# A change to a kernel

A Trainium2 kernel in raw Bass. Each change is traced through the code before it is run; then its result is given, and at the end why.

## The inputs

From the reference program:

~~~python
D_MODEL = 1024
BATCH = 1
SEQ = 256
DEPTH = 2
N_MEM = 256
HEAD_DIM = 64
MIX_WIDTH = D_MODEL
MEM_HEADS = 4
MEM_WIDTH = MEM_HEADS * HEAD_DIM
MAIN_WIDTH = MIX_WIDTH - MEM_WIDTH
SB_HEADS = MAIN_WIDTH // HEAD_DIM
CONV_WIDTH = 3
D_FF = -(-8 * D_MODEL // (3 * 256)) * 256
N_A_LAYERS = DEPTH // 2
N_B_LAYERS = DEPTH - N_A_LAYERS
BLOCK_Q = 128
EPS = 1e-6
DEPTH_2 = 1
GRID_W = 64
CTX_LEN = 256
N_MOD = 6
SGU_WIDTH = 1024
SGU_CHUNK = 128
SGU_GROUPS = 8
SGU_GROUP_DIM = SGU_WIDTH // SGU_GROUPS
GLA_HEADS = 4
GLA_KEY_DIM = D_MODEL // 2
GLA_VAL_DIM = D_MODEL
GLA_HEAD_K = GLA_KEY_DIM // GLA_HEADS
GLA_HEAD_V = GLA_VAL_DIM // GLA_HEADS
GLA_RANK = 16
GLA_GATE_NORMALIZER = 16.0
GLA_CHUNK = 64
D_FF_2 = 2816
CONV_K = 3
IN_SPLITS = (SGU_WIDTH, SGU_WIDTH, GLA_KEY_DIM, GLA_VAL_DIM, D_MODEL, D_MODEL, GLA_KEY_DIM, GLA_VAL_DIM, 2 * GLA_RANK)
D_IN = sum(IN_SPLITS)
OFF_KVG = sum(IN_SPLITS[:6])
_drawn_inputs = setup_inputs
def setup_inputs(seed=0):
    out = dict(first_inputs(seed))
    for name, value in second_inputs(seed + 1).items():
        if name != "x":
            out[name + "_2"] = value
    return out
def setup_inputs(seed=0):
    import zlib
    import numpy as np
    out = dict(_drawn_inputs(seed))
    spreads = {}
    factors = {'kv_norm': 17.176,
     'ffn_norm': 3.302,
     'mem_norm': 8.0,
     'final_norm': 2.761,
     'ctx_2': 3.027,
     'c_ctx_2': 4.365,
     'b_ada_2': 5.273,
     'sgu_ln_g_2': 26.73,
     'sgu_ln_b_2': 200.0,
     'sgu_b_2': 13.506,
     'gla_w2_2': 3.039,
     'gla_b2_2': 8.0,
     'gla_norm_g_2': 15.176,
     'ffn_conv_b_2': 64.0,
     'norm2_g_2': 5.302}
    for name, (base, spread) in spreads.items():
        noise = np.random.default_rng([zlib.crc32(name.encode()), seed]).standard_normal(out[name].shape)
        drawn = base * np.exp(spread * noise) if base else spread * noise
        out[name] = __import__('jax').numpy.asarray(drawn.astype(out[name].dtype))
    for name, factor in factors.items():
        out[name] = (out[name] * factor).astype(out[name].dtype)
    return out
~~~

## The kernel

This version passes the check below. Parts that the changes do not touch are left out, as marked.

~~~python
from contextlib import ExitStack
from itertools import chain
import numpy as np
import concourse.bass as bass
from concourse import mybir
P = 128
D = 1024
KC = D // P
T = 256
TT = T // P
FF = 2816
FC = FF // P
HD = 64
# ... lines 14 to 17 left out
NMOD = 48
GH = 4
GCH = 64
# ... lines 21 to 26 stand in the diff
F32 = mybir.dt.float32
F32R = mybir.dt.float32r
U32 = mybir.dt.uint32
# ... lines 30 to 39 left out
AT, N_SLOTS = {}, 0
for _name, _n in STAGES:
    AT[_name] = N_SLOTS
# ... lines 43 to 61 left out
def bank_of(n):
    first, cycle = max((AT[stage], cycle) for stage, cycle in BANK_CYCLES.items() if AT[stage] <= n)
    return cycle[(n - first) % len(cycle)]
# ... lines 65 to 75 left out
VEC_AT, VEC_N = {}, 0
# ... lines 77 to 99 left out
        self.nc, self.ctx, self.table = nc, ctx, table
# ... lines 101 to 106 left out
    def mark(self, name, *index, by=1):
        sem = SEMAPHORE.get(name, name)
        self.count[sem] = self.count.get(sem, 0) + by
        assert (name, *index) not in self.value, (name, index)
        self.value[(name, *index)] = self.count[sem]
        return self.sem(name), by
    def past(self, name, *index):
        return self.sem(name), self.table[(name, *index)] if self.table else 1
class Pace:
    def __init__(self):
        self.at = 1
# ... lines 118 to 127 left out
class Side:
    def __init__(self, *tasks):
        self.tasks = list(tasks)
    def step(self, times=1):
        for _ in range(times):
            while self.tasks:
                if next(self.tasks[0], "end") != "end":
                    break
                self.tasks.pop(0)
    def finish(self):
        while self.tasks:
            self.step()
def lo_by(n):
    return "lo_pool" if n % 2 and n >= AT["ffn2"] + RING else "lo_dve"
def norm_low(tag, k):
    return ("norm_lo_dve", tag, k)
# ... lines 144 to 146 left out
def build(nc, table, stream, vec, xT, memT, ctxT, c_rows, sq_consts, masks, scan_mask, sgu_bc, sgu_wT, gla_w2, out):
    pe, act, dve, pool, sp = nc.tensor, nc.scalar, nc.vector, nc.gpsimd, nc.sync
    with ExitStack() as ctx:
        def sb(name, shape, dt=F32):
            return ctx.enter_context(nc.sbuf_tensor(name, shape, dt))
        signals = Signals(nc, ctx, table)
        mark, past = signals.mark, signals.past
# ... lines 154 to 160 left out
        RS = sb("RS", [P, 2, T])
        G = [(sb(f"G_hi{i}", [P, T], F32R), sb(f"G_lo{i}", [P, T], F32R)) for i in range(2)]
        GF = sb("GF", [P, T])
        consts = sb("consts", [P, 3 * P])
        mask_sb = sb("mask_sb", [P, 3, P], U32)
        scan_m = sb("scan_m", [P, T])
        V = sb("V", [P, VEC_N])
        MOD = sb("MOD", [P, NMOD, 2])
        GS = sb("GS", [P, 3, KC])
        CROW = sb("CROW", [P, D])
# ... lines 171 to 180 stand in the diff
        def area(at, *shape):
            n = int(np.prod(shape))
            assert at + n <= 24832
            v = ARENA[:, at:at + n]
# ... lines 185 to 189 left out
        PS = ctx.enter_context(nc.psum_tensor("PS", [P, 8, 512], F32))
# ... lines 191 to 214 left out
        VB = [area(12288, TT, D), area(2048, TT, D)]
        QB, QD = area(1024, GH, T), area(14336, 2, GH, T)
# ... lines 217 to 223 stand in the diff
        KDT = SQ[:].rearrange("p c (a t) -> p (c a) t", a=2)
        RS4 = QD[:, 0]
        DEC = small[:, 32:64].rearrange("p (d h n) -> p d h n", d=2, h=GH)
        IMGS = area(0, 2, ROWS + 2, COLS + 2)
# ... lines 228 to 234 stand in the diff
        SH1, SC1, G1, SH2, SC2, G2 = (lambda c, b=0, k=k: MOD[:, 8 * k + c, b:b + 1] for k in range(6))
        def state(m, i):
            return ST[m][:, i] if m < GN - 1 else ST_LAST[i]
# ... lines 238 to 254 left out
        def sync_program():
# ... lines 256 to 258 left out
            for i, (kind, n) in enumerate(LOADS):
# ... lines 260 to 266 left out
                if (kind, n) == ("slot", AT["a_c"]):
                    sp.dma_start(CROW[:], c_rows[:, 0]).then_inc(*mark("c_in", 0, by=16))
# ... lines 269 to 274 left out
            for half in range(2):
                cs = slice(4 * half, 4 * half + 4)
                sp.wait_ge(*past("final", 4 * half + 3))
                sp.dma_start(out[:, cs], OUT[:, cs]).then_inc(*mark("stored", half, by=16))
            sp.wait_ge(*past("stored", 1))
        def pe_program():
# ... lines 281 to 321 left out
            def project(stage, count, h, release, side=None, ready=None, steps=1, order=range(KC)):
                assert n == AT[stage], (stage, n)
                for i in range(count):
                    b = bank_of(n)
                    claim(b)
                    tall(PS[:, b, 0:T], h, ready if i == 0 else None, order=order)
                    emptied[b] = [release(i)]
                    if side:
                        side.step(steps)
# ... lines 331 to 430 left out
            def ffn(l, tail=None):
                gate_up(l, 0, [("h_lo", l, k) for k in range(KC)], within=lambda: residual_sum(l))
                gate_up(l, 1)
                for j in range(2, FC):
                    beside = tail if j >= FC - 6 else None
                    gate_up(l, j, side=beside)
                    down(l, j - 2)
                    if beside:
                        beside.step()
                down(l, FC - 2)
                down(l, FC - 1)
# ... lines 442 to 486 left out
            def block1_end():
# ... lines 488 to 491 left out
                for k in range(KC):
                    if k % 2 == 0:
                        pe.wait_ge(*past("sq", "final", k // 2))
                    row = 32 * (k % 4)
                    last = mm(PS[row:row + 32, 4, 0:T], PAIR[:, k], SQ[:, k], k < 4, k >= 4)
                last.then_inc(*mark("quarters", "final"))
                yield from pace.to(6)
                pe.wait_ge(*past("quartered", "final"))
                for i in range(2):
                    last = mm(PS[:, 4 + i, 0:T], HALVES[:, i], RS[:, 0])
                last.then_inc(*mark("sum", "final"))
                emptied[4] = [("rs_ln", "final")]
                emptied[5] = [("norm_square",)]
            def log_decays(s, pace):
# ... lines 506 to 516 stand in the diff
            def transpose_kd(s, kd, pace, steps):
                for d in range(2):
                    yield from pace.to(steps[d])
# ... lines 520 to 631 left out
            def launch_norms():
# ... lines 633 to 639 left out
                pe.wait_ge(*past("rs", "mem0"))
# ... lines 641 to 670 left out
            side = Side(memory_attention(1), both(stick_schedule(stick_group, lambda: kept), stick_outputs()))
            project("b_q", MC, H, lambda i: ("q", i), side, None, 2)
            kv_ready = [norm_low("kv", k) for k in range(KC)]
            for i in range(MC):
                b = bank_of(n)
                claim(b)
                tall(PS[:, b, 0:T], Y, kv_ready if i == 0 else None)
                emptied[b] = [("k", i)]
                kept += 1
# ... lines 680 to 686 stand in the diff
            project("w_o1", KC, H, lambda i: ("added", 1, i), None, y_ready, order=(0, 1, 2, 3, 6, 7, 4, 5))
            ffn(1)
            side = Side(block1_end())
            side.step()
            project_tokens("ctx_v0", 512, CX, (0, 1), ("vb", 0, 0), side, 2)
# ... lines 692 to 698 stand in the diff
            project_tokens("v1", 512, H2, (2, 3), ("vb", 1, 1), side)
            side.finish()
            side = Side(linear_attention())
            project("u", KC, H2, lambda i: ("u", i), side)
            project_tokens("vs0", 512, H2, (0, 1), ("vsb", 0), side)
            project_tokens("vs1", 512, H2, (2, 3), ("vsb", 1), side)
            project("r", KC, H2, lambda i: ("r", i), side)
            project("ga", KC, H2, lambda i: ("ga", i), side)
# ... lines 707 to 730 left out
        def act_program():
# ... lines 732 to 734 left out
            def fill():
                nonlocal n
                if n >= N_SLOTS:
                    return
                at = raw_of("slot", n)
                act.wait_ge(*past(f"loaded{at}", "slot", n))
                if n >= RING:
                    act.wait_ge(*past("used", n - RING))
                act.activation(w_hi[n % RING][:], raw[at][:], ACT.Copy).then_inc(*mark("hi", n))
                n += 1
            def squares(tag, src, ready, at=SQ):
                for c in range(0, KC, 2):
                    if ready:
                        act.wait_ge(*past(*ready[c // 2]))
                    act.activation(at[:, c:c + 2], src[:, c:c + 2], ACT.Square).then_inc(*mark("sq", tag, c // 2))
            def power(tag, dst, src, scale, ready):
                act.wait_ge(*past(*ready))
                act.activation(dst, src, ACT.Ln, bias=EPS_COL, scale=scale).then_inc(*mark("rs_ln", tag))
                act.wait_ge(*past("rs_ln", tag))
                act.activation(dst, dst, ACT.Exp, scale=-0.5).then_inc(*mark("rs", tag))
            def copy_quarters(tag, b=4):
                act.wait_ge(*past("quarters", tag))
                act.activation(RS_OF[tag], PS[:, b, 0:T], ACT.Copy).then_inc(*mark("quartered", tag))
# ... lines 758 to 762 left out
            def norm_his(tag, dst, shift=None, via=SQ):
                for c in range(KC + 1):
                    if c:
                        k = c - 1
                        act.wait_ge(*past("norm", tag, k))
                        if shift is None:
                            act.activation(dst[0][:, k], via[:, k], ACT.Copy).then_inc(*mark("norm_hi", tag, k))
                        else:
                            act.activation(dst[0][:, k], via[:, k], ACT.Identity,
                                           bias=shift(k)).then_inc(*mark("norm_hi", tag, k))
# ... lines 773 to 784 left out
            def project(stage, count, evac, side=None, steps=1, then=None):
                for i in range(count):
                    evac(i, AT[stage] + i)
                    if then and i == count - 1:
                        then(i)
                    fill()
                    if then and i != count - 1:
                        then(i)
                    if side:
                        side.step(steps)
            def copied(dst, name, *index):
                def evac(i, s):
                    act.wait_ge(*past("used", s))
                    act.activation(dst[:, i], PS[:, bank_of(s), 0:T], ACT.Copy).then_inc(*mark(name, *index, i))
                return evac
# ... lines 800 to 806 stand in the diff
            def project_tokens(stage, width, dst, banks, name, index, side, steps=1):
                parts = KC * width // D
                for part in range(parts):
                    if part == parts - 1:
                        act.wait_ge(*past("used", AT[stage] + part))
                        act.activation(dst, PS[:, banks[0]:banks[1] + 1, 0:width],
                                       ACT.Copy).then_inc(*mark(name, *index))
                    fill()
                    side.step(steps)
            def memory_attention(l):
# ... lines 817 to 819 left out
                for h in range(MEMH):
# ... lines 821 to 824 left out
                    for t in range(TT):
                        i = 2 * h + t
                        act.activation(EX[:, i], PS[:, bs[h], t * T:(t + 1) * T], ACT.Exp, bias=nmx[:, i:i + 1],
                                       scale=HD ** -0.5, accum_out=sm[:, i:i + 1]).then_inc(*mark("ma_exp", l, i))
                for h in range(MEMH):
# ... lines 830 to 832 left out
                    act.activation(PT[:, h], PS[:, bs[h]], ACT.Copy).then_inc(*mark("ma_pt", l, h))
                for c in range(2):
                    yield from pace.to(10 + l + c)
                    act.wait_ge(*past("ma_out", l, c))
                    act.activation(Y_MEM[l][0][:, MC + c], PS[:, 4 + c, 0:T],
                                   ACT.Copy).then_inc(*mark("ma_hi", l, c))
                yield from pace.to(12 + l)
            def residual_square(l, into=None, g=None):
                def then(i):
                    act.wait_ge(*past("added", l, i))
                    act.activation(SQ[:, i], X[:, i], ACT.Square).then_inc(*mark("res_sq", l, i))
                    if into is not None:
                        act.activation(into[0][:, i], X[:, i], ACT.Copy, scale=g(i)).then_inc(*mark("h_hi", l, i))
                return then
            def hidden(l, j):
# ... lines 848 to 850 left out
                act.activation(G[j % 2][0][:], up_product(j), ACT.Copy).then_inc(*mark("g_hi", l, j))
            def context_silu():
                act.wait_ge(*past("c_in", 1))
                act.activation(CROW[:], CROW[:], ACT.Silu).then_inc(*mark("c_silu", 0))
                act.activation(CTX_ROW, CTX_ROW, ACT.Silu).then_inc(*mark("c_silu", 1))
            def ffn(l, tail=None):
                for j in range(FC):
                    beside = tail if j >= FC - 6 else None
                    act.wait_ge(*past("gate", l, j))
                    act.activation(GF[:], GF[:], ACT.Silu).then_inc(*mark("silu", l, j))
                    if j == 0:
                        hidden(l, j)
                    fill()
                    if beside:
                        beside.step()
                    fill()
                    if j == 0 and l == 0:
                        context_silu()
                    if beside:
                        beside.step()
                    if j:
                        hidden(l, j)
                    if j > 1:
                        fill()
                    if beside:
                        beside.step()
                fill()
            def stick_group(g):
# ... lines 879 to 883 left out
                act.activation(LN[:, hs], PS[:, 4:6, 0:NB], ACT.Abs, scale=HD ** -0.5).then_inc(*mark("z_abs", g))
                act.wait_ge(*past("z_abs", g))
                act.activation(LN[:, hs], LN[:, hs], ACT.Exp, scale=-1.0).then_inc(*mark("z_exp", g))
                act.wait_ge(*past("z_exp", g))
                act.activation(LN[:, hs], LN[:, hs], ACT.Ln, bias=1.0).then_inc(*mark("softplus", g))
                yield from nothing(3)
                act.wait_ge(*past("log_a", g))
                act.activation(ZS[:, hs], ZS[:, hs], ACT.Exp).then_inc(*mark("a", g))
                yield
            def stick_outputs():
                pace = Pace()
                for c in range(1, MC, 2):
                    yield from pace.to(14 + c)
                    act.wait_ge(*past("so", c))
                    act.activation(H[0][:, c - 1:c + 1], PS[:, 2 + c // 2].rearrange("p (c t) -> p c t", c=2),
                                   ACT.Copy).then_inc(*mark("so_hi", c // 2))
            def context_rms():
# ... lines 901 to 907 left out
                inverse_rms("ctx", b=5)
            def block1_end():
                pace = Pace()
                squares("final", X, [("x_add", 1, c) for c in range(KC // 2)])
                yield from pace.to(4)
                act.wait_ge(*past("quarters", "final"))
# ... lines 914 to 924 stand in the diff
                act.wait_ge(*past("rs_ln", "norm1"))
# ... lines 926 to 931 stand in the diff
                    act.wait_ge(*past("decay_z", s, d))
                    for hh in range(GH):
                        act.activation(tmp[:, d, hh], PS[:, 4 + 2 * d + hh // 2, (hh % 2) * T:(hh % 2 + 1) * T],
                                       ACT.Abs, bias=gain("gla_b2", d * GH + hh)).then_inc(*mark("decay_abs", s, d, hh))
                    act.wait_ge(*past("decay_abs", s, d, GH - 1))
                    act.activation(tmp[:, d], tmp[:, d], ACT.Exp, scale=-1.0).then_inc(*mark("decay_exp", s, d))
                    act.wait_ge(*past("decay_exp", s, d))
                    act.activation(tmp[:, d], tmp[:, d], ACT.Ln, bias=1.0).then_inc(*mark("decay_ln", s, d))
            def kept_decay(s, d, kd):
                act.wait_ge(*past("decay_left", s, d))
                act.activation(kd[:, d], kd[:, d], ACT.Exp, scale=1.0 / 16).then_inc(*mark("kd_exp", s, d))
            def transposed_kd(s, pace, steps):
                for d in range(2):
                    yield from pace.to(steps[d])
                    act.wait_ge(*past("kd_turned", s, d))
                    act.activation(KDT[:, 8 * d:8 * d + 8],
                                   PS[:, 4 + 2 * d:6 + 2 * d].rearrange("p b (i t) -> p (b i) t", i=4),
                                   ACT.Copy).then_inc(*mark("kdt", s, d))
            def context_states():
# ... lines 951 to 956 left out
                for i in range(2):
                    yield from pace.to(16 + i)
                    act.wait_ge(*past("ctx_state", i))
                    act.activation(ST[0][:, 4 * i:4 * i + 4],
                                   PS[:, 4 + 2 * i:6 + 2 * i].rearrange("p b (i v) -> p (b i) v", i=2),
                                   ACT.Copy).then_inc(*mark("st0", i))
# ... lines 963 to 974 left out
            def spatial_high(c):
                act.wait_ge(*past("sg_gated", c // 2))
                act.activation(Y2[0][:, c - 1:c + 1], UB[:, c - 1:c + 1], ACT.Copy).then_inc(*mark("sg_hi", c // 2))
            def linear_attention():
                pace = Pace()
                yield from log_decays(1, KI, pace)
                for d in range(2):
                    yield from pace.to(5 + 3 * d)
                    act.wait_ge(*past("scan", 1, d, GH - 1))
                    act.activation(QD[:, d], LA[:, d], ACT.Exp, scale=1.0 / 16).then_inc(*mark("q_exp", d))
                    act.activation(KI[:, d], LA[:, d], ACT.Exp, scale=-1.0 / 16).then_inc(*mark("k_exp", d))
# ... lines 986 to 988 left out
                    act.activation(DEC[:, d].rearrange("p h n -> p (h n)"), b4[:, :, e], ACT.Exp,
                                   scale=1.0 / 16).then_inc(*mark("dec", d))
# ... lines 991 to 1028 left out
            for half in range(2):
                act.wait_ge(*past(f"mem_half{half}"))
                for k in range(4 * half, 4 * half + 4):
                    act.activation(Y[0][:, k], MEM[:, k], ACT.Copy,
                                   scale=gain("mem_norm", k)).then_inc(*mark("norm_hi", "mem0", k))
# ... lines 1034 to 1049 left out
            act.wait_ge(*past("used", AT["mem_v0"] + 1))
            act.wait_ge(*past("rs_cols"))
            for t in range(TT):
                act.activation(VM[0][:, t], PS[:, 6 + t, 0:256], ACT.Copy,
                               scale=RS_COLS[:, t:t + 1]).then_inc(*mark("vm0", t))
            fill()
            def conv_first(i):
                act.wait_ge(*past("cu", i))
                act.activation(CV[:, i], CU[:, i, 0:T], ACT.Copy,
                               scale=gain("conv", i)).then_inc(*mark("conv0", i))
            def gated_hi(i):
                act.wait_ge(*past("gated", i))
                act.activation(Y[0][:, i], CV[:, i], ACT.Copy).then_inc(*mark("gated_hi", i))
# ... lines 1063 to 1098 left out
            project("ctx_lr", 1, keep_lr(0), side)
            project("ctx_k", GH, copied(KB[0], "kb", 0), side)
            side.finish()
            act.wait_ge(*past("so", MC - 1))
            act.dma_start(SB, sgu_bc).then_inc(*mark("late_in", 0, by=16))
            act.dma_start(WS, sgu_wT).then_inc(*mark("late_in", 1, by=16))
# ... lines 1105 to 1111 stand in the diff
            fill()
            project_tokens("ctx_v0", 512, VB[0][:, :, 0:512], (0, 1), "vb", (0, 0), side, 2)
            project_tokens("ctx_v1", 512, VB[0][:, :, 512:1024], (2, 3), "vb", (0, 1), side, 2)
            side.finish()
            side = Side(context_states())
            project("lr", 1, keep_lr(1), side)
# ... lines 1118 to 1131 left out
            def merged_hi(i):
                act.wait_ge(*past("merged", i))
                act.activation(Y2[0][:, i], GB[:, i], ACT.Copy).then_inc(*mark("merged_hi", i))
# ... lines 1135 to 1139 left out
            def conv_gate(j):
# ... lines 1141 to 1144 left out
                act.activation(IMGS[:, j % 2, 1:ROWS + 1, 1:COLS + 1], img, ACT.Copy).then_inc(*mark("img", j))
                act.activation(conv_sum(j), img, ACT.Identity, bias=gain("fconv_b", j),
                               scale=gain("fconv", j + 4 * FC)).then_inc(*mark("conv_mid", j))
# ... lines 1148 to 1170 left out
        def dve_program():
            n = 0
            def fill():
                nonlocal n
                if n < N_SLOTS and lo_by(n) == "lo_dve":
                    dve.wait_ge(*past("hi", n))
                    dve.tensor_tensor(w_lo[n % RING][:], raw[raw_of("slot", n)][:], w_hi[n % RING][:],
                                      ALU.subtract).then_inc(*mark("lo_dve", n))
                for a in MODS_AFTER.get(n, ()):
                    modulation(a)
                n += 1
            def modulation(a):
                at = raw_of("mod", a)
# ... lines 1184 to 1196 left out
                if a % KC == KC - 1:
                    k, both = a // KC, 2 if a < CTX_MODS else 1
                    group, at = slice(KC * k, KC * k + KC), VEC_AT["b_ada"] + KC * k
# ... lines 1200 to 1236 left out
            def ahead(count, side, steps=1):
                for _ in range(count):
                    side.step(steps)
                    fill()
            def project(stage, count, evac, side=None, then=None):
                for i in range(count):
                    evac(i, AT[stage] + i)
                    if then and i == count - 1:
                        then(i)
                    fill()
                    if then and i != count - 1:
                        then(i)
                    if side:
                        side.step()
# ... lines 1251 to 1298 left out
            def ffn(l, tail=None):
                dve.wait_ge(*past("rs", f"res{l}"))
                for j in range(FC):
                    side = tail if j >= FC - 6 else None
                    p = j % 2
                    dve.wait_ge(*past("used", gate_slot(l, j)))
                    if j:
                        dve.wait_ge(*past("hidden", l, j - 1))
                    dve.tensor_tensor(GF[:], PS[:, 2 * p, 0:T], RS[:, 0], ALU.mult).then_inc(*mark("gate", l, j))
                    if j:
                        fill()
                    if side:
                        side.step()
                    dve.wait_ge(*past("used", up_slot(l, j)))
                    dve.wait_ge(*past("silu_rs", l, j))
                    dve.tensor_tensor(up_product(j), PS[:, 2 * p + 1, 0:T], GF[:],
                                      ALU.mult).then_inc(*mark("hidden", l, j))
                    if j:
                        fill()
                    if side:
                        side.step()
                    hidden_low(l, j)
                    if j == 0:
                        fill()
                        fill()
                    if j > 1:
                        fill()
                    if side:
                        side.step()
                fill()
            def add_down(l, scale=None):
                for b in range(KC // 2):
# ... lines 1331 to 1334 left out
                    two = slice(2 * b, 2 * b + 2)
# ... lines 1336 to 1374 left out
            def stick_outputs():
                pace = Pace()
                for c in range(1, MC, 2):
                    yield from pace.to(14 + c)
                    dve.wait_ge(*past("so_hi", c // 2))
                    dve.tensor_tensor(H[1][:, c - 1:c + 1], PS[:, 2 + c // 2].rearrange("p (c t) -> p c t", c=2),
                                      H[0][:, c - 1:c + 1], ALU.subtract).then_inc(*mark("so_lo", c // 2))
            def scaled_gain(i, k, b, name):
# ... lines 1383 to 1388 stand in the diff
                yield from norms("kv", X, lambda c: gain("kv", c), ("mix1", RS[:, 0]), Y)
            def memory_norm():
                dve.wait_ge(*past("mem_in"))
                yield from norms("mem1", MEM, lambda c: gain("mem_norm", c), ("mem0", RS[:, 1]), Y,
                                 via=MEM)
            def context_norm():
                dve.wait_ge(*past("mod", 1))
                scaled_gain(0, 1, 1, "norm1")
                scaled_gain(1, 1, 0, "norm1")
                dve.wait_ge(*past("gs", 1))
                f = VEC_AT["final"]
                dve.tensor_tensor(GS[:, 1], GS[:, 1], V[:, f:f + KC], ALU.mult).then_inc(*mark("gs_final"))
                yield from norms("ctx", CTX, lambda c: GS[:, 0, c:c + 1], ("ctx", RS_OF["ctx"]), CX,
                                 lambda c: SH1(c, 1), CTX)
            def pair_weights():
                f = VEC_AT["final"]
# ... lines 1405 to 1410 stand in the diff
            def block1_end():
                pace = Pace()
                add_down(1)
                yield from pace.to(6)
                dve.wait_ge(*past("sum", "final"))
                dve.wait_ge(*past("rs_square", "final"))
                dve.tensor_tensor(RS[:, 1], PS[:, 5, 0:T], RS[:, 1], ALU.mult).then_inc(*mark("norm_square"))
                dve.wait_ge(*past("rs", "norm1"))
                dve.tensor_tensor(RS[:, 1], RS[:, 0], RS[:, 1], ALU.mult).then_inc(*mark("rs_both"))
# ... lines 1420 to 1424 left out
            def block1_output():
                dve.wait_ge(*past("norm_lo_dve", "norm1", KC - 1))
                for c in range(KC):
                    dve.scalar_tensor_tensor(X[:, c], X[:, c], gain("final", c), RS[:, 0], ALU.mult,
                                             ALU.mult).then_inc(*mark("x_final", c))
                    if c % 2:
                        yield
            def log_decays(s, tmp, pace, steps):
# ... lines 1433 to 1440 left out
                for d in range(2):
# ... lines 1442 to 1444 left out
                    dve.tensor_tensor(tmp[:, d], LA[:, d], tmp[:, d], ALU.subtract).then_inc(*mark("decay", s, d))
                    yield from pace.to(steps[d] + 1)
                    dve.wait_ge(*past("decay", s, d))
                    for hh in range(GH):
                        first = scan_m[:] if s else ONES[:, 0:1].to_broadcast([P, T])
                        src, dst = tmp[:, d, hh], LA[:, d, hh]
                        if d:
                            src, dst = src[:, ::-1], dst[:, ::-1]
# ... lines 1453 to 1461 left out
            def context_states():
                pace = Pace()
                dve.wait_ge(*past("norm_hi", "norm1", KC - 1))
# ... lines 1465 to 1490 left out
            def vs_units():
                mv = small[:, 24:28].rearrange("p (t a) -> p t a", t=2)
                dve.wait_ge(*past("rs", "sgu"))
# ... lines 1494 to 1496 left out
            def spatial_gated(c):
                two = slice(c - 1, c + 1)
# ... lines 1499 to 1508 left out
            def spatial_low(c):
                two = slice(c - 1, c + 1)
                dve.wait_ge(*past("sg_hi", c // 2))
                dve.tensor_tensor(Y2[1][:, two], UB[:, two], Y2[0][:, two],
                                  ALU.subtract).then_inc(*mark("sg_lo", c // 2))
# ... lines 1514 to 1524 left out
            def kept_decay(d):
# ... lines 1526 to 1529 left out
                dve.tensor_tensor(k4, b4[:, :, e:e + 1].to_broadcast([P, GH * GN, GCH]), b4,
                                  ALU.subtract).then_inc(*mark("decay_left", 1, d))
# ... lines 1532 to 1539 left out
            def kept_scores(d):
                dve.wait_ge(*past("sc_zero"))
                dve.wait_ge(*past("scores", d))
                dve.copy_predicated(SCF[:, d], mask_sb[:, 1 + d].unsqueeze(1).to_broadcast([P, 8, P]),
                                    PS[:, 4 + 2 * d:6 + 2 * d].rearrange("p b (i c) -> p (b i) c",
                                                                         i=4)).then_inc(*mark("sc", d))
            def silu_r(c):
                dve.wait_ge(*past("sig_r"))
                dve.scalar_tensor_tensor(RB[:, c], RB[:, c], gain("gla_g", c), GB[:, c], ALU.mult,
# ... lines 1549 to 1555 stand in the diff
                decayed_keys(1, 0, KD)
                yield from pace.to(9)
                decayed_queries(0)
# ... lines 1559 to 1598 left out
                for hh in range(GH):
                    yield from pace.to(37 + hh + hh // 2)
                    two = slice(2 * hh, 2 * hh + 2)
# ... lines 1602 to 1607 left out
            def ob_low(hh):
                two = slice(2 * hh, 2 * hh + 2)
                dve.wait_ge(*past("ob_hi", hh))
                dve.tensor_tensor(H2[1][:, two], SQ[:, two], H2[0][:, two],
                                  ALU.subtract).then_inc(*mark("ob_lo", hh))
            dve.memset(EPS_COL, EPS).then_inc(*mark("init", 0))
# ... lines 1614 to 1621 left out
            for c in range(0, KC, 2):
                dve.tensor_tensor(SQ[:, c:c + 2], MEM[:, c:c + 2], MEM[:, c:c + 2],
                                  ALU.mult).then_inc(*mark("sq_dve", "mem0", c // 2))
# ... lines 1625 to 1632 left out
            dve.wait_ge(*past("rs", "mem0"))
            for i in range(2):
                dve.wait_ge(*past("used", AT["mem_k0"] + i))
# ... lines 1636 to 1653 left out
            def gate_b(i, s):
                dve.wait_ge(*past("used", s))
                dve.wait_ge(*past("conv2", i))
                dve.tensor_tensor(CV[:, i], PS[:, bank_of(s), 0:T], CV[:, i], ALU.mult).then_inc(*mark("gated", i))
            def gated_low(i):
                dve.wait_ge(*past("gated_hi", i))
                dve.tensor_tensor(Y[1][:, i], CV[:, i], Y[0][:, i], ALU.subtract).then_inc(*mark("gated_lo", i))
# ... lines 1661 to 1674 left out
            side = Side(kv_norm())
            ahead(2, side, 2)
# ... lines 1677 to 1679 left out
            ahead(MC, side, 2)
            dve.wait_ge(*past("mask_kept", 1))
            for i in range(MC):
# ... lines 1683 to 1689 stand in the diff
            side = Side(block1_end())
            side.step()
            fill()
# ... lines 1693 to 1699 stand in the diff
            def branch_a(i, s):
                dve.wait_ge(*past("used", s))
                dve.wait_ge(*past("sig_a"))
                dve.tensor_tensor(GA[:, i], PS[:, bank_of(s), 0:T], GA[:, i], ALU.mult).then_inc(*mark("br_a", i))
# ... lines 1704 to 1707 left out
            def branch_b(i, s):
                dve.wait_ge(*past("used", s))
                dve.wait_ge(*past("sig_b"))
                dve.tensor_tensor(GB[:, i], PS[:, bank_of(s), 0:T], GB[:, i], ALU.mult).then_inc(*mark("br_b", i))
                dve.wait_ge(*past("br_b", i))
                dve.tensor_tensor(GB[:, i], GA[:, i], GB[:, i], ALU.add).then_inc(*mark("merged", i))
            def merged_low(i):
                dve.wait_ge(*past("merged_hi", i))
                dve.tensor_tensor(Y2[1][:, i], GB[:, i], Y2[0][:, i], ALU.subtract).then_inc(*mark("merged_lo", i))
# ... lines 1717 to 1751 left out
            dve.wait_ge(*past("rs", "out"))
            for c in range(KC):
                dve.scalar_tensor_tensor(OUT[:, c], X[:, c], gain("final2", c), RS[:, 0], ALU.mult,
                                         ALU.mult).then_inc(*mark("final", c))
        def pool_program():
            n = 0
            def fill():
                nonlocal n
                if n < N_SLOTS and lo_by(n) == "lo_pool":
                    pool.wait_ge(*past("hi", n))
                    pool.tensor_tensor(w_lo[n % RING][:], raw[raw_of("slot", n)][:], w_hi[n % RING][:],
                                       ALU.subtract).then_inc(*mark("lo_pool", n))
                n += 1
# ... lines 1765 to 1787 left out
            def ffn(l):
                for j in range(FC):
                    pool.wait_ge(*past("silu", l, j))
                    pool.tensor_tensor(GF[:], GF[:], RS[:, 0], ALU.mult).then_inc(*mark("silu_rs", l, j))
                    fills(2)
                    if j > 1:
# ... lines 1794 to 1807 stand in the diff
            output_projection(1)
            ffn(1)
            fills(8)
            fills(17)
            def linear_attention():
# ... lines 1813 to 1816 left out
                for half in range(2):
                    yield from pace.to(36 + 2 * half)
                    pool.wait_ge(*past("rs", f"head{half}"))
                    pool.wait_ge(*past("silu_r", KC - 1))
                    for hh in (2 * half, 2 * half + 1):
                        two = slice(2 * hh, 2 * hh + 2)
# ... lines 1823 to 1854 left out
def _fm(a):
    return np.ascontiguousarray(a.T.reshape(-1, P, a.shape[0]).transpose(1, 0, 2))
def _cols(v):
    v = v.reshape(-1, v.shape[-1])
    return v.reshape(v.shape[0], -1, P).transpose(2, 0, 1).reshape(P, -1)
def layout(i):
    w_ada = i["w_ada_2"][0]
    mods = w_ada.T.reshape(NMOD, P, D)
    a_in, w_in, kv, b_in = i["a_in"][0], i["w_in_2"][0], i["w_kv_shared"], i["b_in"][0]
# ... lines 1864 to 1871 stand in the diff
    up = i["ffn_w_up_2"][0]
    parts = [_tall(mkv[0], 0, 2), _wide(mkv[0], 256, 256)]
    parts += [_tall(a_in, 18, 2), _tall(a_in, 6, 12), _tall(a_in, 0, 6), _tall(i["w_o"][0], 0, KC)]
    parts += _ffn(i["w_gate"][0], i["w_up"][0], i["w_down"][0])
    parts += [_tall(mkv[1], 0, 2), _wide(mkv[1], 256, 256), _tall(b_in, MC, 2), _tall(b_in, 0, MC), _tall(kv, 0, MC), _wide(kv, MAIN, 512),
              _wide(kv, MAIN + 512, 256), lr, _tall(w_in, k, 4), _tall(i["w_o"][1], 0, KC)]
# ... lines 1878 to 1898 left out
    a, b = np.arange(P)[:, None], np.arange(P)[None, :]
    consts = np.concatenate([a == b, a + b >= 0, a >= b], axis=1).astype(np.float32)
    same = a // GCH == b // GCH
    masks = np.stack([a < b, same & (a <= b), same & (a >= b)], axis=1).astype(np.uint32)
    scan = np.broadcast_to((np.arange(T) % GCH != 0).astype(np.float32), (P, T)).copy()
    w2 = i["gla_w2_2"][0]
    return {
        "stream": stream, "vec": vec, "xT": _fm(i["x"][0]), "memT": _fm(i["mem"][0]), "ctxT": _fm(i["ctx_2"][0]),
# ... lines 1907 to 1913 stand in the diff
    from concourse.bass_utils import run_bass_kernel_spmd
    arrays = layout({k: np.asarray(v) for k, v in inputs.items()})
# ... lines 1916 to 1925 left out
~~~

## The check

Each version is built for the chip and then run in the instruction-level simulator with its race detector on. The run must end, and the outputs must be finite and agree with the reference within bounds. A version can fail by a data race, a semaphore race, a deadlock, NaN or inf, wrong values, a read of memory that it has not written, or a refusal by the build. The simulator fills memory that was never written with NaN and refuses most reads of bytes that still belong to an earlier tile.

## Change 1, to the kernel above

~~~diff
--- before.py
+++ after.py
@@ -21,6 +21,7 @@
 GN = T // GCH
 ROWS, COLS = 4, 64
 RANK = 16
+STACK = 96
 EPS = 1e-6
 RING = 4
 RAW = 6
@@ -171,10 +172,14 @@
         EPS_COL = sb("EPS_COL", [P, 1])[:]
         small = sb("small", [P, 64])
         W2 = sb("W2", [P, 512])
-        LR = sb("LR", [P, 2, T])
+        LR = sb("LR", [P, T])
+        CTX_LR = sb("CTX_LR", [P, T], F32R)
         with ExitStack() as shared:
             ARENA = shared.enter_context(nc.sbuf_tensor("ARENA", [P, 24832], F32))
-        sb("below", [P, 15488])
+        sb("below", [P, 8192])
+        W2S, X_LR = sb("W2S", [P, 2, 512], F32R), sb("X_LR", [P, T], F32R)
+        LRS = [CTX_LR[0:STACK], X_LR[0:STACK]]
+        sb("between", [P, 15488 - 8192 - 1024 - T])
         CX_lo, CX_hi = sb("CX_lo", [P, KC, T], F32R), sb("CX_hi", [P, KC, T], F32R)
         CX = (CX_hi, CX_lo)
         sb("above", [P, 24832 - 19584])
@@ -217,7 +222,8 @@
         KI, KD = area(4096, 2, GH, T), area(6144, 2, GH, T)
         CKI, CKD = KI, KD
         ST = [area(at, 2 * GH, 256) for at in (16384, 18432, 12288)]
-        ST_LAST = [CROW[:, k * 256:(k + 1) * 256] for k in range(GH)] + [two[:, k] for two in (LR, RS) for k in range(2)]
+        ST_LAST = [CROW[:, k * 256:(k + 1) * 256] for k in range(GH)] + [W2[:, 0:256], W2[:, 256:512],
+                                                                        RS[:, 0], RS[:, 1]]
         SC = KD
         SCF = SC.rearrange("p d h (t c) -> p d (h t) c", t=TT)
         LA = SQ[:].rearrange("p (d h) t -> p d h t", d=2)
@@ -228,7 +234,7 @@
         OUT = area(0, KC, T)
         H2, Y2 = Y, H
         RS_COLS = small[:, 32:34]
-        RS_OF = {"mem0": RS[:, 1], "mix0": RS[:, 0], "mix1": RS[:, 0], "ctx": LR[:, 1], "out": RS[:, 0]}
+        RS_OF = {"mem0": RS[:, 1], "mix0": RS[:, 0], "mix1": RS[:, 0], "ctx": LR[:], "out": RS[:, 0]}
         def gain(name, c):
             at = VEC_AT[name] + c
             return V[:, at:at + 1]
@@ -506,11 +512,11 @@
                 for d in range(2):
                     yield from pace.to(1 + d)
                     claim(4 + 2 * d, 5 + 2 * d)
-                    pe.wait_ge(*past("lr", s))
+                    pe.wait_ge(*past("w2_lo", d))
+                    pe.wait_ge(*past("lr_lo", s))
                     for hh in range(GH):
                         last = mm(PS[:, 4 + 2 * d + hh // 2, (hh % 2) * T:(hh % 2 + 1) * T],
-                                  W2[32 * d:32 * d + RANK, hh * P:(hh + 1) * P],
-                                  LR[32 * d:32 * d + RANK, s], hh % 2 == 0, True)
+                                  W2S[0:STACK, d, hh * P:(hh + 1) * P], LRS[s], hh % 2 == 0, True)
                     last.then_inc(*mark("decay_z", s, d))
                     emptied[4 + 2 * d] = emptied[5 + 2 * d] = [("decay_abs", s, d, GH - 1),
                                                                ("decay_min", s, d, GH - 1)]
@@ -680,7 +686,7 @@
                 side.step()
             project_tokens("kv_v0", 512, Y, (0, 1), ("vs", 0), side)
             project_tokens("kv_v1", 256, Y, (2, 3), ("vs", 1), side)
-            project("ctx_lr", 1, CX, lambda i: ("lr", 0), side, [norm_low("ctx", k) for k in range(KC)])
+            project("ctx_lr", 1, CX, lambda i: ("lr_lo", 0), side, [norm_low("ctx", k) for k in range(KC)])
             project("ctx_k", GH, CX, lambda i: ("kb", 0, i), side)
             side.finish()
             y_ready = [("so_lo", c // 2) for c in range(MC)] + [("ma_lo", 1, c) for c in range(2)]
@@ -692,7 +698,7 @@
             project_tokens("ctx_v1", 512, CX, (2, 3), ("vb", 0, 1), side, 2)
             side.finish()
             side = Side(context_states())
-            project("lr", 1, H2, lambda i: ("lr", 1), side, [norm_low("norm1", k) for k in range(KC)])
+            project("lr", 1, H2, lambda i: ("lr_lo", 1), side, [norm_low("norm1", k) for k in range(KC)])
             project("k", GH, H2, lambda i: ("kb", 1, i), side)
             project("q", GH, H2, lambda i: ("qb", i), side)
             project_tokens("v0", 512, H2, (0, 1), ("vb", 1, 0), side)
@@ -800,7 +806,7 @@
             def keep_lr(s):
                 def evac(i, at):
                     act.wait_ge(*past("used", at))
-                    act.activation(LR[:, s], PS[:, bank_of(at), 0:T], ACT.Copy).then_inc(*mark("lr", s))
+                    act.activation(LRS[s], PS[0:STACK, bank_of(at), 0:T], ACT.Copy).then_inc(*mark("lr_hi", s))
                 return evac
             def left(i, s):
                 pass
@@ -914,11 +920,11 @@
                 act.activation(RS[:, 0], PS[:, 4, 0:T], ACT.Copy).then_inc(*mark("quartered", "final"))
                 yield from pace.to(6)
                 act.wait_ge(*past("sum", "final"))
-                act.activation(LR[:, 1], PS[:, 4, 0:T], ACT.Ln, bias=EPS_COL,
+                act.activation(LR[:], PS[:, 4, 0:T], ACT.Ln, bias=EPS_COL,
                                scale=1.0 / (16 * D)).then_inc(*mark("rs_ln", "final"))
                 act.wait_ge(*past("rs_ln", "final"))
-                act.activation(RS[:, 1], LR[:, 1], ACT.Exp, scale=-1.0).then_inc(*mark("rs_square", "final"))
-                act.activation(RS[:, 0], LR[:, 1], ACT.Exp, scale=-0.5).then_inc(*mark("rs", "final"))
+                act.activation(RS[:, 1], LR[:], ACT.Exp, scale=-1.0).then_inc(*mark("rs_square", "final"))
+                act.activation(RS[:, 0], LR[:], ACT.Exp, scale=-0.5).then_inc(*mark("rs", "final"))
                 act.wait_ge(*past("norm_square"))
                 act.activation(RS[:, 1], RS[:, 1], ACT.Ln, bias=EPS_COL,
                                scale=1.0 / (16 * D)).then_inc(*mark("rs_ln", "norm1"))
@@ -926,6 +932,12 @@
                 act.activation(RS[:, 1], RS[:, 1], ACT.Exp, scale=-0.5).then_inc(*mark("rs", "norm1"))
                 yield from pace.to(8)
                 yield from norm_his("norm1", H2, lambda c: SH1(c))
+            def rank_weights():
+                act.wait_ge(*past("second_in", 2))
+                for d in range(2):
+                    act.activation(W2S[0:STACK, d], W2[0:STACK], ACT.Copy,
+                                   scale=gain("halves", d)[0:STACK]).then_inc(*mark("w2_hi", d))
+                yield
             def log_decays(s, tmp, pace):
                 for d in range(2):
                     yield from pace.to(2 + d)
@@ -1105,7 +1117,7 @@
             project("w_o1", KC, left, then=residual_square(1, H2, lambda c: gain("ffn1", c)))
             inverse_rms("res1")
             act.preload_act_table(ACT.Silu)
-            ffn(1)
+            ffn(1, Side(rank_weights()))
             exp_set()
             side = Side(block1_end())
             side.step()
@@ -1383,6 +1395,10 @@
                 at = VEC_AT[name]
                 dve.scalar_tensor_tensor(GS[:, i], MOD[:, 8 * k:8 * k + 8, b], 1.0, V[:, at:at + 8], ALU.add,
                                          ALU.mult).then_inc(*mark("gs", i))
+            def rank_low(s, at):
+                dve.wait_ge(*past("lr_hi", s))
+                dve.tensor_tensor(LRS[s][32:64], PS[32:64, bank_of(at), 0:T], LRS[s][32:64],
+                                  ALU.subtract).then_inc(*mark("lr_lo", s))
             def kv_norm():
                 dve.wait_ge(*past("norm_hi", "mix1", KC - 1))
                 dve.wait_ge(*past("norm_lo_dve", "mix1", KC - 1))
@@ -1405,6 +1421,10 @@
                 squared = V[:, f:f + KC].rearrange("p (c a) -> p c a", a=1).to_broadcast([P, KC, 16])
                 for i in range(2):
                     dve.tensor_scalar(HALVES[:, i], ONES, gain("halves", i), None, ALU.mult)
+                for d in range(2):
+                    dve.wait_ge(*past("w2_hi", d))
+                    dve.scalar_tensor_tensor(W2S[64:STACK, d], W2[64:STACK], gain("halves", d)[64:STACK],
+                                             W2S[64:STACK, d], ALU.mult, ALU.subtract).then_inc(*mark("w2_lo", d))
                 dve.memset(PAIR[:, :, 0:16], 1.0)
                 dve.tensor_tensor(PAIR[:, :, 16:32], squared, squared, ALU.mult).then_inc(*mark("pair"))
                 yield
@@ -1549,7 +1569,7 @@
                                          ALU.mult).then_inc(*mark("silu_r", c))
             def linear_attention():
                 pace = Pace()
-                dve.wait_ge(*past("second_in", 3))
+                dve.wait_ge(*past("second_in", 1))
                 yield from log_decays(1, KI, pace, (3, 6))
                 yield from pace.to(8)
                 kept_decay(1)
@@ -1683,7 +1703,9 @@
                 kept += 1
                 side.step()
                 fill()
-            ahead(11, side)
+            ahead(6, side)
+            rank_low(0, AT["ctx_lr"])
+            ahead(5, side)
             side.finish()
             project("w_o1", KC, residual(1), then=residual_low(1, H2, lambda c: gain("ffn1", c)))
             ffn(1, Side(pair_weights()))
@@ -1693,7 +1715,10 @@
             ahead(8, side, 2)
             side.finish()
             side = Side(both(context_states(), block1_output()))
-            ahead(17, side)
+            side.step()
+            rank_low(1, AT["lr"])
+            fill()
+            ahead(16, side)
             side.finish()
             side = Side(linear_attention())
             ahead(5 * KC, side)
@@ -1794,14 +1819,13 @@
                         fill()
                 fills(2)
             pool.wait_ge(*past("x_in"))
-            for i, (dst, src) in enumerate(((mask_sb[:], masks), (scan_m[:], scan_mask), (W2[0:RANK, :], gla_w2[0]),
-                                            (W2[32:32 + RANK, :], gla_w2[1]))):
+            for i, (dst, src) in enumerate(((mask_sb[:], masks), (scan_m[:], scan_mask), (W2[0:STACK], gla_w2))):
                 pool.dma_start(dst, src).then_inc(*mark("second_in", i, by=16))
             fills(8)
             fills(2 + 3 * MC)
             output_projection(0)
             ffn(0)
-            pool.wait_ge(*past("second_in", 3))
+            pool.wait_ge(*past("second_in", 0))
             pool.memset(AM.bitcast(U32), 0).then_inc(*mark("mask_kept", 0))
             pool.tensor_copy(FMASK, causal).then_inc(*mark("mask_kept", 1))
             fills(2 + 2 + 2 + MC + MC + 6 + 5)
@@ -1864,8 +1888,8 @@
     at = np.cumsum([0, 8, 8, 4, 8, 8, 8, 4, 8])
     u, vs, q, r, ga, gb, k, v, lr_at = (int(a) for a in at)
     wlr = np.zeros((D, P), np.float32)
-    wlr[:, 0:RANK] = w_in[:, lr_at * P:lr_at * P + RANK]
-    wlr[:, 32:32 + RANK] = w_in[:, lr_at * P + RANK:lr_at * P + 2 * RANK]
+    for at in range(0, STACK, 2 * RANK):
+        wlr[:, at:at + 2 * RANK] = w_in[:, lr_at * P:lr_at * P + 2 * RANK]
     lr = _tall(wlr, 0, 1)
     mkv = i["w_mem_kv"]
     values = [_wide(w_in, v * P, 512), _wide(w_in, v * P + 512, 512)]
@@ -1907,7 +1931,7 @@
         "c_rows": np.ascontiguousarray(np.broadcast_to(c2, (P, 2, D))), "sq_consts": consts, "masks": masks, "scan_mask": scan,
         "sgu_bc": np.ascontiguousarray(np.broadcast_to(i["sgu_b_2"][0], (P, KC, P))),
         "sgu_wT": np.ascontiguousarray(i["sgu_w_2"][0].transpose(2, 0, 1)),
-        "gla_w2": np.ascontiguousarray(w2),
+        "gla_w2": np.tile(w2.reshape(2 * RANK, 512), (STACK // (2 * RANK), 1)),
     }
 def kernel(**inputs):
     import concourse.bacc as bacc
~~~

### Trace

1. Hunks in order.
 - `STACK = 96`.
 - `LR` shrinks to [P, T]; `CTX_LR` [P, T] F32R is new.
 - "below" is split: `W2S` (1024 columns), `X_LR` (256), "between".
 - `ST_LAST` entries 4 to 7 become the two `W2` halves and `RS`.
 - `RS_OF["ctx"]` is `LR[:]`.
 - PE `log_decays` waits on `w2_lo` and `lr_lo` and contracts 96 rows from `W2S`, `LRS[s]`. Both lr projections release on `lr_lo`.
 - ACT `keep_lr` marks `lr_hi`; `block1_end` uses `LR[:]`; `rank_weights` marks `w2_hi` in ffn(1)'s tail.
 - DVE adds `rank_low` and a `w2_lo` loop in `pair_weights`, waits for `second_in` 1 instead of 3, and places `rank_low(0)` and `rank_low(1)`.
 - Pool issues three `second_in` DMAs instead of four and waits for index 0 instead of 3.
 - Layout repeats the 32 rank columns and the 32 rows of w2 three times.

2. Space. `LR` was 512 columns; `LR` plus `CTX_LR` is 256 + 256 = 512. Overlay: 8192 + 1024 + 256 + (15488 - 8192 - 1024 - 256 = 6016) = 15488, so `CX_lo` keeps its place. The persistent footprint is unchanged.

3. Do the new overlays collide? `W2S` lies on arena columns 8192 to 9216 and `X_LR` on 9216 to 9472. Printed areas include `QB` 1024-2048, `VB[1]` 2048-4096, `KI` 4096-6144, `KD` 6144-8192, `VB[0]` 12288-14336, `QD` 14336-16384, `ST` from 16384, 18432 and 12288, `IMGS` 0-792 and `OUT` 0-2048. None touches 8192-9472. Lines 191 to 214 hold other areas and are left out, so no clash is shown.

4. Numerics. Rows of `LRS`: 0-31 high, 32-63 `PS - high` (low), 64-95 high. Rows of `W2S[:, d]`: 0-63 high, 64-95 `W2 * halves - high` (low). The 96-row product is hi·hi + lo·hi + hi·lo. Is `gain("halves", d)` a 0/1 mask? `HALVES` is built from it and splits PAIR's 16-column groups, with the sum scaled by 1/(16·D), which fits a 0/1 mask. `w2.reshape(2 * RANK, 512)` puts direction 0 in rows 0-15, as `w_in[:, lr_at * P:...]` orders the columns. The values match.

5. Operands. `rank_low` reads PSUM partitions 32-63 and SBUF 32-63, so it has only one PSUM input. The `w2_lo` instruction starts both SBUF tensors, its scalar and its output at 64, one quadrant. Each matmul writes 256 fp32 in one bank, from operands starting at partition 0. `W2[0:STACK]` is filled by a 96-row DMA; rows 96-127 are not read before `ST_LAST` writes them.

6. PSUM release. ACT reads the lr bank and marks `lr_hi`. DVE waits on `past("lr_hi", s)`, reads it and marks `lr_lo`, which is the release. ACT and DVE do not overlap on the bank, and PE's next claim follows both. The change from `lr` to `lr_lo` loses nothing.

7. Does `pair_weights` deadlock against `rank_weights`? At j = 16 DVE marks `gate`, does its 47th ffn fill (2 + 2 + 14·3 + 1), then steps and waits on `w2_hi`. ACT waits on `gate`, does Silu, does its 47th fill and steps into `rank_weights`. DVE's 47th fill already needed ACT's 47th. ACT's step then depends only on `second_in` 2. No cycle forms.

8. `rank_low(0)` comes after `ahead(6, side)`. The slots there are 4 + 2 for kv_v and then ctx_lr, so it sits before the seventh step and fill. The seventh DVE fill already followed ACT's `keep_lr(0)`, which waits for `used` of ctx_lr. The difference is that the seventh `side.step` now comes after that block. PE needs `norm_low("ctx", k)` before ctx_lr; where DVE runs the ctx norms is in lines left out. No cycle can be shown. `rank_low(1)` follows one step and precedes the first fill; norm1 was finished by the preceding `side.finish()`.

9. Reuse of `W2` as state. ACT's reads end at `w2_hi`, and DVE waits for those before its own reads, long before linear attention. PE no longer reads `W2` in `log_decays`. `LR[:]` keeps the role that `LR[:, 1]` had for the ctx and final norms.

10. `second_in` increments. The Pool loop issues `pool.dma_start(dst, src).then_inc(*mark("second_in", i, by=16))` three times with no wait between. `mark` keys the semaphore by name without the index, so all share one: recorded values 16, 32, 48. Old waits asked for index 3 = 64, the whole total. ACT's `past("second_in", 2)` asks for 48, the total, and is sound.

11. Pool now waits on `past("second_in", 0)`, which is ≥ 16. Must those 16 come from the mask load? On this path each of the 16 SDMA engines posts its own +1 once its own share lands. The Trainium skill's "DMA: Bandwidth & Descriptors" says that two DMAs in flight on one semaphore can meet an earlier threshold before the earlier one has fully landed, and that placing them on the same queue does not order them. With engines 0-14 having finished masks, and one of them scan as well, the count is 16 while engine 15's mask share is missing. `tensor_copy(FMASK, causal)` and later `mask_sb` reads rest on this wait.

12. DVE's `past("second_in", 1)` asks for 32 before reading `scan_m`. W2 increments can supply part of that 32. Could another wait cover it? DVE earlier waits on `w2_hi`, which ACT issues after 48, so by then DVE transitively knows that all three landed. That use is closed by `dve.wait_ge(*past("w2_hi", d))`.

13. Does anything cover Pool's wait in the same way? It stands after `ffn(0)`, whose wait (`silu`) comes from an engine that printed lines do not show waiting on `second_in` before ffn(1). ACT's only printed wait on it is in ffn(1)'s tail, later. The elapsed time makes the loads likely finished, but no edge says so. Elsewhere printed code avoids partial thresholds: `loaded{at}` and `mem_half{half}` have their own names, and `stored` and `c_in` are awaited at index 1.

14. Weighing. The arithmetic, overlay sizes, operands and PSUM handover hold on the printed lines. The placement of `rank_low(0)` is a lesser risk that hidden lines decide. The first firm fault is Pool's wait for 16 on a semaphore with three unordered 16-step DMA increments outstanding: different increments can meet it. Data in a timed run would likely be right, so the forecast is a report by the race detector of a semaphore race at that wait, not wrong numbers.

Verdict before the run: it fails with a semaphore race (chance of passing: 27 in 100).

### Result

The version failed with a semaphore race.

~~~text
SemaphoreRace: Pool (I-15335) waits for semaphore $211 second_in >= 16, which can be met by Pool (I-15266) (incremented it to 16) and also by Pool (I-15268) (incremented it to 48): on hardware the wait may pass after either.
~~~

## Why change 1 failed

Another version passed the same check. Against the failing version:

~~~diff
--- before.py
+++ after.py
@@ -1569,7 +1569,7 @@
                                          ALU.mult).then_inc(*mark("silu_r", c))
             def linear_attention():
                 pace = Pace()
-                dve.wait_ge(*past("second_in", 1))
+                dve.wait_ge(*past("second_in", 2))
                 yield from log_decays(1, KI, pace, (3, 6))
                 yield from pace.to(8)
                 kept_decay(1)
@@ -1825,7 +1825,7 @@
             fills(2 + 3 * MC)
             output_projection(0)
             ffn(0)
-            pool.wait_ge(*past("second_in", 0))
+            pool.wait_ge(*past("second_in", 2))
             pool.memset(AM.bitcast(U32), 0).then_inc(*mark("mask_kept", 0))
             pool.tensor_copy(FMASK, causal).then_inc(*mark("mask_kept", 1))
             fills(2 + 2 + 2 + MC + MC + 6 + 5)
~~~

Pool issues three loads back to back. Each ends with `.then_inc(*mark("second_in", i, by=16))`, and `mark` keys one semaphore by name, so the recorded values are 16, 32 and 48. No wait separates them. The change then has Pool run `pool.wait_ge(*past("second_in", 0))`, a wait for 16, before `pool.tensor_copy(FMASK, causal)`.

The message says that wait "can be met by Pool (I-15266)" and "also by Pool (I-15268)", which incremented to 48. I-15266 is likely the mask load and I-15268 the `W2` load.

The rule comes from a skill page and matches the message. Every SWDGE load posts +1 from each of 16 engines, and with several loads in flight on one semaphore a partial threshold can fill before the earlier load has landed. Fifteen mask increments plus one scan increment make 16.

The old kernel waited at index 3, value 64, its full total. The repair waits at index 2, value 48, again the full total. That is a cure for Pool. The repaired DVE wait had the same partial form, at 32, but `w2_hi` already ordered its data; whether it alone would be reported was not run.

A chip could be harmed: nothing printed orders the mask's landing before Pool's reads. The time that passes makes it unlikely; not run.

The trace in hindsight. The forecast was right, and for the reported cause. Step 11 decided it, resting on the values 16, 32 and 48 of step 10. Recounted: the 47 fills in step 7 hold on both engines (2 + 2 + 42 + 1), and so does the 15 + 1 = 16 of step 11. The second partial wait, DVE's 32 in step 12, is changed in the passing version, so it is absent there. The passing version keeps the `rank_low(0)` placement, so the doubt of step 8 about a deadlock is settled for the simulator. Steps 3, 8 and 13 leaned on left-out lines: areas, the lines before `ahead(MC, side, 2)`, and parts of Pool's program. The pass also shows no overlay clash met by the simulator.

To carry over. When a change lowers a wait on a semaphore shared by several DMAs in flight, check that every increment which the new threshold does not count is ordered after the wait or after the increments that it counts, or that the waiting engine already knows from an earlier wait that all of them landed, or that each DMA has its own semaphore.
